# A change to a kernel

A Trainium2 kernel in raw Bass. Each change is traced through the code before it is run; then its result is given, and at the end why.

## The inputs

From the reference program:

~~~python
D_MODEL = 1024
BATCH = 1
SEQ = 256
DEPTH = 2
GRID_W = 64
CTX_LEN = 256
N_MIXERS = 4
EPS = 1e-6
ROPE_THETA = 10000.0
Q_BLOCK = 128
FNET_GROUPS = 8
FNET_GROUP_DIM = D_MODEL // FNET_GROUPS
DIFF_HEAD_DIM = 64
DIFF_HEADS = D_MODEL // (2 * DIFF_HEAD_DIM)
HGRN_EXPAND = 128
HGRN_HEADS = D_MODEL // HGRN_EXPAND
HGRN_HEAD_V = D_MODEL // HGRN_HEADS
HGRN_FORGET_DIM = HGRN_HEADS * HGRN_EXPAND
HGRN_CHUNK = 64
GQA_HEAD_DIM = 128
GQA_Q_HEADS = D_MODEL // GQA_HEAD_DIM
GQA_KV_HEADS = 2
GQA_GROUP = GQA_Q_HEADS // GQA_KV_HEADS
D_FF = -(-8 * D_MODEL // (3 * 256)) * 256
N_FNET_LAYERS = len(range(0, DEPTH, N_MIXERS))
N_DIFF_LAYERS = len(range(1, DEPTH, N_MIXERS))
N_HGRN_LAYERS = len(range(2, DEPTH, N_MIXERS))
N_GQA_LAYERS = len(range(3, DEPTH, N_MIXERS))
DEPTH_2 = 1
N_META = 16
MLA_HEADS = 8
MLA_NOPE = 128
MLA_ROPE = 64
MLA_V = 128
MLA_Q_RANK = 256
MLA_KV_RANK = 256
MLA_WIDTH = MLA_HEADS * MLA_V
ROPE_BASE = 10000.0
NA_HEADS = 16
NA_HEAD_DIM = 64
def setup_inputs(seed=0):
    out = dict(first_inputs(seed))
    for name, value in second_inputs(seed + 1).items():
        if name != "x":
            out[name + "_2"] = value
    return out
def setup_inputs(seed=0):
    import zlib
    import numpy as np
    out = dict(_drawn_inputs(seed))
    spreads = {}
    factors = {'fnet_b_out': 7.473,
     'diff_q_gain': 8.0,
     'diff_k_gain': 8.0,
     'diff_lambda': 2.975,
     'diff_subln_gain': 5.308,
     'norm_w_2': 5.962,
     'q_lat_norm_w_2': 8.0,
     'kv_lat_norm_w_2': 8.0,
     'mla_qn_w_2': 8.0,
     'mla_qpe_w_2': 8.0,
     'mla_kn_w_2': 8.0,
     'mla_kpe_w_2': 8.0,
     'na_q_norm_w_2': 8.0,
     'na_k_norm_w_2': 8.0,
     'na_meta_bias_2': 3.872}
    for name, (base, spread) in spreads.items():
        noise = np.random.default_rng([zlib.crc32(name.encode()), seed]).standard_normal(out[name].shape)
        drawn = base * np.exp(spread * noise) if base else spread * noise
        out[name] = jnp.asarray(drawn.astype(out[name].dtype))
    for name, factor in factors.items():
        out[name] = (out[name] * factor).astype(out[name].dtype)
    return out
~~~

## The kernel

This version passes the check below. Parts that the changes do not touch are left out, as marked.

~~~python
import math
from contextlib import ExitStack
import numpy as np
import concourse.bass as bass
from concourse import mybir
F32 = mybir.dt.float32
F32R = mybir.dt.float32r
ACT = mybir.ActivationFunctionType
ALU = mybir.AluOpType
AX_X = mybir.AxisListType.X
P = 128
D = 1024
KD = D // P
L = 256
# ... lines 15 to 24 left out
N_META = 16
L2 = L + N_META
MLA_HEADS, MLA_NOPE, MLA_ROPE, MLA_V, MLA_RANK = 8, 128, 64, 128, 256
NA_HEADS, NA_DIM, NA_WIN_R, NA_WIN_C = 16, 64, 8, 16
# ... lines 29 to 31 left out
SPLIT_SLOTS = 4
AHEAD = SPLIT_SLOTS
SLAB = 2048
HALF = SLAB // 2
# ... lines 36 to 38 left out
RUN = REL_C * (SLOTS_R - 1) + GRID_W
RUNS_AT = 6400
BIAS_W = N_META + SLOTS_R * GRID_W + N_META
def shape_tables():
    eye = np.eye(P)
    half = np.kron(np.eye(2), np.ones((64, 64)))
# ... lines 45 to 59 left out
    row = np.repeat(np.arange(ROWS, dtype=f32), GRID_W)
# ... lines 61 to 98 left out
    at, out = 0, {}
# ... lines 100 to 104 left out
G = slab_starts()
NAV_G = [G["mix"] + 2 * s for s in range(4)]
UQ_G = [G["mix"] + 1, G["mix"] + 3]
# ... lines 108 to 117 left out
    _group.update(first=len(ADA_SLABS), pairs_before=sum(x["n"] for x in ADA_GROUPS[:_g]))
    for _i, _slot in enumerate(_group["slots"]):
        ADA_SLABS.append(dict(group=_g, p=_i // 2, half=_i % 2, slot=_slot,
                              use=sum(x["slot"] == _slot for x in ADA_SLABS)))
# ... lines 122 to 127 left out
def build(nc, d, out):
    with ExitStack() as ctx:
# ... lines 130 to 133 left out
        ps = ctx.enter_context(nc.psum_tensor("ps", [P, 8, 512], F32))
# ... lines 135 to 137 left out
        HW = L2 + L
        hh = sb("hh", [P, KD, HW], F32R)
        hl = sb("hl", [P, KD, HW], F32R)
# ... lines 141 to 143 left out
        wh = sb("wh", [P, SPLIT_SLOTS, HALF], F32R)
        wl = sb("wl", [P, SPLIT_SLOTS, HALF], F32R)
        big = sb("big", [P, 13824])
        tab = sb("tab", [P, KEPT])
        ex = sb("ex", [P, 2, 2, 512])
        sq = sb("sq", [P, 2, HW])
        rstd = sb("rstd", [P, 2, HW])
        nrm = sb("nrm", [P, 2, HW])
        t1 = sb("t1", [P, L2])
# ... lines 153 to 164 left out
        gb = sb("gb", [P, KD, 2])
        cond = sb("cond", [P, 2 * KD])
        eps_c = sb("eps_c", [P, 1])
        sml = sb("sml", [P, 16])
        nm = sb("nm", [P, 3, 2])
# ... lines 170 to 175 stand in the diff
        for name in list(TABLE_COLS)[:N_KEPT]:
            T[name] = tab[:, at:at + TABLE_COLS[name]]
            at += TABLE_COLS[name]
        def view(at, n, pattern=None, **kw):
            v = big[:, at:at + n]
            return v.rearrange(pattern, **kw) if pattern else v
# ... lines 182 to 204 left out
        def ada_piece(buf):
            return ada_buf[buf // 2][:, buf % 2 * 1024:(buf % 2 + 1) * 1024].rearrange("p (k n) -> p k n", k=2)
        dq = view(0, 2048, "p (h n) -> p h n", h=8)
        dk = view(2048, 4096, "p (h n) -> p h n", h=8)
# ... lines 209 to 215 stand in the diff
        mg = view(9616, 2048, "p (h n) -> p h n", h=8)
        lat32 = ex[:].rearrange("p a b c -> p (a b c)")[:, 0:2 * HW].rearrange("p (k n) -> p k n", k=2)
        nq = view(0, 2048, "p (h n) -> p h n", h=8)
        nkx = view(2048, 8 * (L2 + N_META), "p (h n) -> p h n", h=8)
        ng = view(4352, 2048, "p (h n) -> p h n", h=8)
        runs = view(RUNS_AT, NA_HEADS * RUN, "p (h n) -> p h n", h=NA_HEADS)
        bias = view(RUNS_AT + NA_HEADS * RUN, 4 * BIAS_W, "p (s n) -> p s n", s=4)
        nv_real = view(11664, 2048, "p (t e) -> p t e", t=2)
        assert RUNS_AT + NA_HEADS * RUN + 4 * BIAS_W <= 11664
# ... lines 225 to 230 stand in the diff
            if at < 512:
                return tab[0:N_META, ROTARY_AT + at:ROTARY_AT + at + n]
            return x_ctx_flat[0:N_META, 6 * L + at - 512:6 * L + at - 512 + n]
        def par_of(name, k=0, n=1):
# ... lines 235 to 246 left out
        rounded = sem("half_rounded")
        split = sem("half_split")
# ... lines 249 to 263 left out
        v_ch = sem("dve_chain")
# ... lines 265 to 291 left out
        s_ucp = sem("unit_copied")
        s_urdy = sem("unit_ready")
        s_sc = sem("scores_done")
        s_mx = sem("row_max")
        s_ex = sem("exp_done")
        s_lam = sem("lambda_applied")
        s_w = sem("weights_ready")
        s_tr = sem("weights_turned")
        s_trc = sem("weights_copied")
        s_pv = sem("pv_done")
# ... lines 302 to 304 left out
        s_on = sem("o_scaled")
        s_or = sem("o_rounded")
        s_os = sem("o_split")
# ... lines 308 to 315 left out
        def positive(eng, s, value):
            if type(value) is int and value <= 0:
                return
            eng.wait_ge(s, value)
        def raw_half(at):
            g, half = divmod(at, 2)
            v = raw[:, g % RAW_SLOTS, :]
            if G["ffn0_out"] <= g < G["ffn0_out"] + 11 or G["ffn1_out"] <= g < G["ffn1_out"] + 11 \
                    or g >= G["out2"]:
                return v[:, half * D:(half + 1) * D], D, 1
            if g == G["kpe"]:
                return v[:, half * 256:(half + 1) * 256], 256, 1
# ... lines 328 to 333 stand in the diff
            return v.rearrange("p (k n) -> p k n", k=k) if k > 1 else v
# ... lines 335 to 345 stand in the diff
                         src.rearrange("(k p) n -> p k n", p=P)).then_inc(landed[at % RAW_SLOTS], 16)
        def tile_of(which, at, k, n):
            return which[:, at % SPLIT_SLOTS, 0:k * n].rearrange("p (k n) -> p k n", k=k)
        def product(o, w_hi, w_lo, m_hi, m_lo, first, last, **kw):
            nc.tensor.matmul(o, w_hi, m_hi, start=first, stop=False, **kw)
            nc.tensor.matmul(o, w_hi, m_lo, start=False, stop=False, **kw)
            return nc.tensor.matmul(o, w_lo, m_hi, start=False, stop=last, **kw)
# ... lines 353 to 368 left out
        NORMS = {
# ... lines 370 to 379 left out
        BASE, SPLIT_BASE, at = {}, {}, 0
# ... lines 381 to 432 left out
        def norm_dve(dve, name):
# ... lines 434 to 447 left out
            def shifted(k):
# ... lines 449 to 452 left out
                for _, off, w, _, shift in parts:
                    src = nrm[:, k % 2, at:at + w]
# ... lines 455 to 467 left out
        def squares_added(pool, name):
            n = sum(p[2] for p in NORMS[name][2])
            for k in range(1, N_ADDED):
# ... lines 471 to 476 left out
                nc.gpsimd.tensor_tensor(sq_acc[:, 0:n], first, sq[:, k % 2, 0:n], ALU.add).then_inc(s_added, 1)
# ... lines 478 to 483 left out
                    nc.tensor.matmul(ps[:, bank, 0:b - a], T["ones"], sq_acc[:, a:b], start=True, stop=False)\
# ... lines 485 to 488 left out
                ins = nc.tensor.matmul(ps[:, bank, 0:b - a], T["ones"], sq[:, k % 2, a:b], start=(k == 0),
                                       stop=(k == tiles - 1))
# ... lines 491 to 494 left out
        def unit(kind, q, k, col, cols, width, frees, **kw):
            return dict(kind=kind, q=q, k=k, col=col, cols=cols, w=width, frees=frees, **kw)
        def seg(dst, a, b):
            return (dst, a, b)
        DIFF_UNITS, LAT_UNITS, GATE_UNITS, MLA_UNITS, NA_GATE_UNITS, NA_UNITS = [], [], [], [], [], []
        for h in range(8):
            DIFF_UNITS.append(unit("head", 2 * G["diff_k"] + h, KD, 0, P, NT, 1,
                                   red="half", dim=64, gain="dk", rope=("cos_d", "sin_d", L),
                                   out=[seg(dk[:, h, L:NT], L, NT)], dst=dk[:, h, 0:L]))
        for h in range(8):
            DIFF_UNITS.append(unit("head", 2 * G["diff_q"] + h, KD, 0, P, L, 1,
                                   red="half", dim=64, gain="dq", rope=("cos_d", "sin_d", L), out=[],
                                   dst=dq[:, h, :]))
        for s in range(4):
# ... lines 509 to 533 stand in the diff
                         dst=nv_of(t, s * 256, 256)) for t in range(3)]
        na_v = [na_value_units(s) for s in range(4)]
        MLA_UNITS.append(na_v[0][0])
        for s in range(4):
# ... lines 538 to 546 stand in the diff
        for m in range(8):
            GATE_UNITS.append(unit("silu", 2 * G["gmla"] + m, KD, 0, P, L, 1, dst=mg[:, m, :]))
        for m in range(8):
            NA_UNITS.append(unit("head", 2 * G["naq"] + m, KD, 0, P, L, 1, red="half",
                                 dim=64, gain="naq", rope=None, out=[seg(nq[:, m, :], 0, L)]))
        for m in range(8):
            NA_UNITS.append(unit("head", 2 * G["nak"] + m, KD, 0, P, L2, 1, red="half",
                                 dim=64, gain="nak", rope=None,
# ... lines 555 to 577 left out
        def unit_out(u):
            bank = u["u"] % 3
            if u["kind"] == "token":
                return ps[0:u["w"], bank, 0:u["cols"]]
            return ps[0:u["cols"], bank, 0:u["w"]]
# ... lines 583 to 587 left out
        def unit_start(pe, u, first_of_half):
            if first_of_half:
                pe.wait_ge(split, u["q"] + 1)
            if u["u"] >= 3:
# ... lines 592 to 594 left out
                else:
                    pe.wait_ge(s_ucp, v["c"] + 1)
        def unit_tile(u, k):
            mh, ml = (ah, al) if "src" in u else (hh, hl)
# ... lines 599 to 601 left out
            first, last = k == 0, k == u["k"] - 1
            if u["kind"] == "token":
# ... lines 604 to 611 left out
                        return w[:, at:at + 2, k * P:(k + 1) * P]
                oo = o.rearrange("p (h e) -> p h e", h=2)
                nc.tensor.matmul(oo, mh[:, k, tok], cols(wh), start=first, stop=False)
                nc.tensor.matmul(oo, mh[:, k, tok], cols(wl), start=False, stop=False)
                ins = nc.tensor.matmul(oo, ml[:, k, tok], cols(wh), start=False, stop=last)
# ... lines 617 to 624 stand in the diff
                c = slice(u["col"], u["col"] + u["cols"])
                m = slice(off, off + u["w"])
                ins = product(o, whv[:, k, c], wlv[:, k, c], mh[:, k, m], ml[:, k, m], first, last)
            if last:
                if u["frees"]:
# ... lines 630 to 632 left out
        def units_pe(pe, phase, h_base=None, before=0):
            for i in range(len(phase) + 2):
# ... lines 635 to 652 left out
                if 2 <= i and phase[i - 2].get("rope"):
# ... lines 654 to 657 left out
                    nc.tensor.matmul(ps[0:m, 5 + u["r"] % 2, 0:w], T["rot"][0:m, 0:m],
                                     nrm[0:m, u["h"] % 2, 0:w], start=True, stop=True).then_inc(s_urot, 1)
# ... lines 660 to 666 left out
        def units_act(act, link, phase):
            for i in range(len(phase) + 1):
                if i < len(phase):
                    u = phase[i]
                    unit_done(act, u)
                    if u["kind"] == "head":
                        positive(act, s_usum, u["h"] - 1)
                        nc.scalar.activation(sq[0:u["cols"], u["h"] % 2, 0:u["w"]], unit_out(u),
# ... lines 675 to 681 stand in the diff
                    act.wait_ge(s_usum, u["h"] + 1)
                    positive(act, s_unrm, u["h"])
                    link(nc.scalar.activation(rstd[0:m, 1, 0:w], ps[0:m, 3 + u["h"] % 2, 0:w], ACT.Ln,
                                              bias=eps_c[0:m, 0:1], scale=1.0 / u["dim"]))
                    nc.scalar.activation(rstd[0:m, 0, 0:w], rstd[0:m, 1, 0:w], ACT.Exp,
                                         scale=-0.5).then_inc(s_urs, 1)
                for q in halves_after(phase, i):
                    round_next(act, q)
        def units_dve(dve, link, phase):
            for i in range(len(phase) + 2):
                if 1 <= i <= len(phase) and phase[i - 1]["kind"] == "head":
# ... lines 693 to 697 left out
                    if u["rope"]:
                        w = u["rope"][2]
                        old = [v for v in ROPED if v["h"] == u["h"] - 2]
                        if old:
                            dve.wait_ge(s_urdy, old[0]["r"] + 1)
# ... lines 703 to 708 left out
                if i >= 2 and phase[i - 2].get("rope"):
# ... lines 710 to 712 left out
                    dve.wait_ge(s_unrm, u["h"] + 1)
                    positive(dve, s_urdy, u["r"])
                    tile = nrm[0:m, u["h"] % 2, 0:w]
                    link(nc.vector.tensor_tensor(t1[0:m, 0:w], tile, T[cos][0:m, 0:w], ALU.mult))
# ... lines 717 to 723 stand in the diff
            if done:
                dve.wait_ge(s_urdy, done[-1]["r"] + 1)
        def chunk_plan(keys):
# ... lines 727 to 733 stand in the diff
        for name, a in ATT.items():
            a.update(name=name, steps=2 * a["heads"], s0=step_base, h0=head_base, g0=group_base, m0=map_base)
            a["groups"] = a["heads"] // a["pair"]
            step_base += a["steps"]
            head_base += a["heads"]
            group_base += a["groups"]
# ... lines 740 to 754 stand in the diff
            return ps[:, 6 + f % 2, 0:L]
        def att_pe(pe, a, tail=None):
            for i in range(a["steps"] + 6):
                if i < a["steps"]:
                    h, t = divmod(i, 2)
                    if i >= 2:
                        pe.wait_ge(s_ex, a["m0"] + (i - 1) * a["maps"])
                    for c in range(a["maps"]):
                        pairs = scores_of(a, h, t, c)
                        for j, (w, m) in enumerate(pairs):
                            ins = nc.tensor.matmul(ps[:, score_bank(a, i, c), 0:a["keys"]], w, m,
                                                   start=(j == 0), stop=(j == len(pairs) - 1))
                    ins.then_inc(s_sc, 1)
                if i % 2 == 1 and 0 <= (i - 5) // 2 < a["heads"]:
                    h = (i - 5) // 2
                    f = h // a["pair"]
                    pe.wait_ge(s_trc, a["s0"] + 2 * h + 2)
                    if h % a["pair"] == 0:
                        positive(pe, s_on, a["g0"] + f - 1)
                    part = P // a["pair"]
                    row = h % a["pair"] * part
                    plan = chunk_plan(a["keys"])
                    for j, (_, n) in enumerate(plan):
                        ins = nc.tensor.matmul(o_psum(a, f)[row:row + part, :], values_of(a, h, j, n),
                                               turned(a)[0:n, h % 2, j, :], start=(j == 0), stop=(j == len(plan) - 1))
                    ins.then_inc(s_pv, 1)
                if a["name"] == "diff" and i % 2 == 0 and 0 <= (i - 6) // 2 < a["heads"]:
                    sub_sum(pe, a, (i - 6) // 2)
                if 2 <= i < a["steps"] + 2:
                    j0 = i - 2
                    pe.wait_ge(s_w, a["s0"] + j0 + 1)
                    positive(pe, s_trc, a["s0"] + j0 - 1)
                    for j, (at, n) in enumerate(chunk_plan(a["keys"])):
                        ins = nc.tensor.transpose(ps[0:n, 4 + j0 % 2, j * P:(j + 1) * P],
                                                  a["ex"][:, j0 % a["deep"], 0, at:at + n], T["ident"])
                    ins.then_inc(s_tr, 1)
                if tail:
                    tail(i)
        def sub_sum(pe, a, h):
            pe.wait_ge(s_osq, h + 1)
            nc.tensor.matmul(ps[:, 6 + h % 2, L:2 * L], T["ones"], sq[:, h % 2, 0:L], start=True,
                             stop=True).then_inc(s_osum, 1)
        def att_act(act, link, a):
            diff = a["name"] == "diff"
            for i in range(a["steps"] + 10):
                if i < a["steps"]:
                    for c in range(a["maps"]):
                        act.wait_ge(s_mx, a["s0"] + i + 1)
                        src = ps[:, score_bank(a, i, c), 0:a["keys"]]
                        r = i % a["deep"]
                        if i >= a["deep"]:
                            act.wait_ge(s_tr, a["s0"] + i - a["deep"] + 1)
                        nc.scalar.activation(a["ex"][:, r, c, 0:a["keys"]], src, ACT.Exp,
                                             bias=nm[:, r, c:c + 1],
                                             accum_out=sm[:, r, c:c + 1]).then_inc(s_ex, 1)
                if 2 <= i < a["steps"] + 2:
                    j0 = i - 2
                    h, t = divmod(j0, 2)
                    act.wait_ge(s_tr, a["s0"] + j0 + 1)
                    if h >= 2:
                        act.wait_ge(s_pv, a["h0"] + h - 1)
                    full = [c for c in chunk_plan(a["keys"]) if c[1] == P]
                    ins = nc.scalar.activation(
                        turned(a)[:, h % 2, 0:len(full), t * P:(t + 1) * P],
                        ps[:, 4 + j0 % 2, 0:len(full) * P].rearrange("p (c n) -> p c n", c=len(full)), ACT.Copy)
                    if len(full) < len(chunk_plan(a["keys"])):
                        ins = nc.scalar.activation(turned(a)[0:N_META, h % 2, len(full), t * P:(t + 1) * P],
                                                   ps[0:N_META, 4 + j0 % 2, len(full) * P:(len(full) + 1) * P],
                                                   ACT.Copy)
                    ins.then_inc(s_trc, 1)
                if diff and i % 2 == 1 and 0 <= (i - 5) // 2 < a["heads"]:
                    h = (i - 5) // 2
                    act.wait_ge(s_pv, a["h0"] + h + 1)
                    positive(act, s_osum, h - 1)
                    nc.scalar.activation(sq[:, h % 2, 0:L], o_psum(a, h), ACT.Square).then_inc(s_osq, 1)
                if diff and i % 2 == 0 and 0 <= (i - 6) // 2 < a["heads"]:
                    h = (i - 6) // 2
                    act.wait_ge(s_osum, h + 1)
                    positive(act, s_on, h)
                    link(nc.scalar.activation(rstd[:, 1, 0:L], ps[:, 6 + h % 2, L:2 * L], ACT.Ln, bias=eps_c[:, 0:1],
                                              scale=1.0 / P))
                    nc.scalar.activation(rstd[:, 0, 0:L], rstd[:, 1, 0:L], ACT.Exp, scale=-0.5)\
                        .then_inc(s_ors, 1)
                f, rest = divmod(i - (8 if diff else 2 * a["pair"] + 4), 2 * a["pair"])
# ... lines 839 to 851 stand in the diff
            n, deep, exp = a["keys"], a["deep"], a["ex"]
            def inverse(i):
                dve.wait_ge(s_ex, a["m0"] + (i + 1) * a["maps"])
                return mark(nc.vector.reciprocal(rc[:, i % deep, 0:a["maps"]], sm[:, i % deep, 0:a["maps"]]))
            def weights(i, inverted):
                j = i % deep
                dve.wait_ge(v_ch, inverted)
                if diff:
# ... lines 860 to 864 left out
                    nc.vector.scalar_tensor_tensor(out=exp[:, j, 0, 0:n], in0=exp[:, j, 1, 0:n],
                                                   scalar=rc[:, j, 1:2], in1=exp[:, j, 0, 0:n],
                                                   op0=ALU.mult, op1=ALU.add).then_inc(s_w, 1)
                else:
                    nc.vector.tensor_scalar(exp[:, j, 0, 0:n], exp[:, j, 0, 0:n], rc[:, j, 0:1], None,
                                            ALU.mult).then_inc(s_w, 1)
            for i in range(a["steps"] + 10):
                if i < a["steps"]:
                    dve.wait_ge(s_sc, a["s0"] + i + 1)
                if 1 <= i <= a["steps"] and not diff:
                    inverted = inverse(i - 1)
                if i < a["steps"]:
                    b = score_bank(a, i, 0)
                    nc.vector.tensor_reduce(nm[:, i % deep, 0:a["maps"]], ps[:, b:b + a["maps"], 0:n], AX_X,
                                            ALU.max, negate=True).then_inc(s_mx, 1)
# ... lines 880 to 883 left out
                if diff:
                    if i % 2 == 1 and 0 <= (i - 7) // 2 < a["groups"]:
# ... lines 886 to 888 left out
                        nc.vector.scalar_tensor_tensor(out=nrm[:, f % 2, 0:L], in0=o_psum(a, f),
                                                       scalar=subg[:, 0:1], in1=rstd[:, 0, 0:L],
                                                       op0=ALU.mult, op1=ALU.mult).then_inc(s_on, 1)
                    if i % 2 == 1 and 0 <= (i - 9) // 2 < a["groups"]:
                        o_split(dve, a, (i - 9) // 2)
                else:
                    per = 2 * a["pair"]
                    f, rest = divmod(i - per - 3, per)
                    if rest == 0 and 0 <= f < a["groups"]:
                        dve.wait_ge(s_pv, a["h0"] + a["pair"] * (f + 1))
                        positive(dve, s_os, a["g0"] + f - 1)
                        nc.vector.tensor_tensor(nrm[:, f % 2, 0:L], o_psum(a, f), mg[:, f, :],
                                                ALU.mult).then_inc(s_on, 1)
# ... lines 902 to 907 stand in the diff
            return NA_S0 + 2 * (i + 1)
        def na_pe(pe, tail):
            for i in range(NA_STEPS + 4):
                if i < NA_STEPS:
                    f, t = divmod(i, 2)
                    off = N_META if t == 0 else 0
                    if i >= 2:
                        pe.wait_ge(s_mx, na_max_done(i - 2))
# ... lines 916 to 919 left out
                    ins.then_inc(s_sc, 1)
                if 2 <= i < NA_STEPS + 2:
                    j0 = i - 2
                    main, meta = (0, L) if j0 % 2 == 0 else (N_META, 0)
                    pe.wait_ge(s_w, NA_S0 + j0 + 1)
                    if j0 >= 2:
                        pe.wait_ge(s_trc, NA_S0 + j0 - 1)
# ... lines 927 to 930 left out
                if i % 2 == 0 and 0 <= (i - 4) // 2 < 8:
                    f = (i - 4) // 2
                    pe.wait_ge(s_trc, NA_S0 + 2 * f + 2)
                    if f >= 1:
                        pe.wait_ge(s_on, NA_G0 + f)
# ... lines 936 to 939 left out
                    ins.then_inc(s_pv, 1)
                if 2 <= i < NA_STEPS + 2:
                    if j0 >= 1:
                        pe.wait_ge(s_trc, NA_S0 + j0)
# ... lines 944 to 946 left out
                    ins.then_inc(s_tr, 1)
                tail(i)
        def na_act(act):
            for i in range(NA_STEPS + 5):
                if i < NA_STEPS:
                    for c in range(2):
                        act.wait_ge(s_mx, na_max_done(i) - 1 + c)
                        nc.scalar.activation(ex3[:, i % 3, c, :], ex3[:, i % 3, c, :], ACT.Exp, scale=-1.0,
                                             bias=nm[:, i % 3, c:c + 1],
                                             accum_out=sm[:, i % 3, c:c + 1]).then_inc(s_ex, 1)
                if 2 <= i < NA_STEPS + 2:
                    j0 = i - 2
# ... lines 959 to 1188 left out
        def _(act):
            def link(ins):
                a_count[0] += 1
                ins.then_inc(a_ch, 1)
                act.wait_ge(a_ch, a_count[0])
# ... lines 1194 to 1314 left out
            ffn_out(1, G["ffn1_out"], L, "second")
            units_act(act, link, LAT_UNITS)
            act.wait_ge(s_ucp, LAT_UNITS[-1]["c"] + 1)
            norm_act(act, link, "lat")
# ... lines 1319 to 1325 stand in the diff
            na_act(act)
            round_next(act, 2 * G["out2"], 16)
            act.wait_ge(s_top, 1)
            nc.scalar.activation(big[:, 0:512], ps[:, 0, :], ACT.Copy).then_inc(s_fo, 1)
            act.wait_ge(used, 2 * G["end"])
            nc.scalar.activation(big[:, D:D + 512], ps[:, 2, :], ACT.Copy).then_inc(s_fo, 1)
        @block.vector
        def _(dve):
            def link(ins):
                v_count[0] += 1
                ins.then_inc(v_ch, 1)
                dve.wait_ge(v_ch, v_count[0])
            def mark(ins):
                v_count[0] += 1
                ins.then_inc(v_ch, 1)
                return v_count[0]
# ... lines 1342 to 1361 left out
            def ada_group_out(gi):
# ... lines 1363 to 1365 left out
                nc.vector.tensor_tensor(
# ... lines 1367 to 1369 left out
                    ALU.add).then_inc(s_adav, n)
# ... lines 1371 to 1587 left out
                            act_split(1, k, k, L, 0)
            ffn1_turn(0, q1)
            with dve.Fori(0, 4) as i:
                for t in range(2):
                    ffn1_turn(2 * i + 1 + t, q1 + 4 + 4 * t)
# ... lines 1593 to 1603 stand in the diff
            split_next(dve, 2 * G["out2"], 16)
            dve.wait_ge(s_top, 1)
            nc.vector.tensor_copy(big[:, 512:D], ps[:, 1, :]).then_inc(s_fov, 1)
            dve.wait_ge(used, 2 * G["end"])
            nc.vector.tensor_copy(big[:, D + 512:2 * D], ps[:, 3, :]).then_inc(s_fov, 1)
        @block.tensor
        def _(pe):
            pe.wait_ge(s_rows, 48)
            nc.tensor.transpose(ps[:, 0, 0:N_ADA], rows[0:N_ADA, 0:P], T["ident"][0:N_ADA, 0:N_ADA])
            nc.tensor.transpose(ps[:, 0, N_ADA:N_ADA + N_PAR], rows[0:N_PAR, P:2 * P],
                                T["ident"][0:N_PAR, 0:N_PAR]).then_inc(s_turn, 1)
            pe.wait_ge(s_turn_v, 2)
            for c in range(2):
                ins = nc.tensor.matmul(ps[:, 3 - 2 * c, c:c + 1], T["ones"][64 * c:64 * c + 64, :],
                                       sml[64 * c:64 * c + 64, 0:1], start=True, stop=True)
            ins.then_inc(s_turn, 1)
            def ada_slab(i):
                slab = ADA_SLABS[i]
                group = ADA_GROUPS[slab["group"]]
                first, last = i == group["first"], i == group["end"] - 1
# ... lines 1624 to 1628 left out
                    ins = nc.tensor.matmul(ps[32 * j:32 * j + 32, 6, :], condw[:, 4 * slab["half"] + j, at:at + 32],
                                           ada_slot(slab["slot"])[:, j, :], start=first, stop=last)
# ... lines 1631 to 1850 left out
            pe.wait_ge(s_urdy, 16)
            pe.wait_ge(s_ucp, 16)
            steps = ATT["diff"]["steps"]
            diff_out = [2 * G["diff_out"] + m for m in range(KD)]
            def head_split(k):
                pe.wait_ge(s_os, k + 1)
            def diff_tail(i):
                if i in (steps + 1, steps + 3):
                    pe.wait_ge(s_ex, ATT["diff"]["maps"] * steps)
# ... lines 1860 to 1882 left out
            units_pe(pe, GATE_UNITS, before=1)
            pe.wait_ge(s_h, BASE["lat"] + 2)
            units_pe(pe, MLA_UNITS)
            pe.wait_ge(s_urdy, ROPED[-1]["r"] + 1)
# ... lines 1887 to 1900 stand in the diff
            pe.wait_ge(s_ucp, NA_GATE_UNITS[-1]["c"] + 1)
            def out_half(k):
# ... lines 1903 to 1909 stand in the diff
                            nc.tensor.matmul(ps[:, 2 * t + m // 4, m % 4 * P:(m % 4 + 1) * P],
                                             x_lat[:, m, t * P:(t + 1) * P], T["ident"], start=False,
                                             stop=False, skip_group_check=True)
                for t in range(2):
# ... lines 1914 to 1925 left out
            def na_tail(i):
                if i == NA_STEPS + 1:
                    pe.wait_ge(s_mx, na_max_done(NA_STEPS - 1))
# ... lines 1929 to 1966 left out
~~~

## The check

Each version is built for the chip and then run in the instruction-level simulator with its race detector on. The run must end, and the outputs must be finite and agree with the reference within bounds. A version can fail by a data race, a semaphore race, a deadlock, NaN or inf, wrong values, a read of memory that it has not written, or a refusal by the build. The simulator fills memory that was never written with NaN and refuses most reads of bytes that still belong to an earlier tile.

## Change 1, to the kernel above

~~~diff
--- before.py
+++ after.py
@@ -170,6 +170,8 @@
         sm = sb("sm", [P, 3, 2])
         rc = sb("rc", [P, 3, 2])
         ex3 = ex[:].rearrange("p a b c -> p (a b c)")[:, 0:6 * L2].rearrange("p (s c n) -> p s c n", s=3, c=2)
+        PAIR = L2 + N_META
+        exm = ex[:].rearrange("p a b c -> p (a b c)")[:, 0:3 * 2 * PAIR].rearrange("p (s n) -> p s n", s=3)
         meta_b = sb("meta_b", [P, NA_HEADS * N_META])
         subg = sb("subg", [P, 1])
         T, at = {}, 0
@@ -209,7 +211,7 @@
         dv = view(6144, 4096, "p (t e) -> p t e", t=4)
         exd = view(10240, 3072, "p (s c n) -> p s c n", s=3, c=2)
         qn = view(0, 2048, "p (h n) -> p h n", h=8)
-        qp = view(2048, 2048, "p (h n) -> p h n", h=8)
+        qp = view(2048, 1024, "p (f n) -> p f n", f=4)
         kn = view(4096, 8 * L2, "p (h n) -> p h n", h=8)
         kp = view(6272, L2)
         mv = view(6544, 3072, "p (t e) -> p t e", t=3)
@@ -225,6 +227,8 @@
         x_ctx_flat = x_ctx[:].rearrange("p k n -> p (k n)")
         wT = x_ctx_flat.rearrange("p (s c n) -> p s c n", s=2, c=4)
         wT3 = x_ctx_flat[:, 0:6 * L].rearrange("p (s c n) -> p s c n", s=2, c=3)
+        wT2 = x_ctx_flat[:, 0:4 * L].rearrange("p (c j n) -> p c j n", c=2, j=2)
+        wTm = x_ctx_flat[0:32 + N_META, 4 * L:5 * L]
         def nv_of(t, at, n):
             if t < 2:
                 return nv_real[:, t, at:at + n]
@@ -328,6 +332,19 @@
             k, n = (2, 768) if g in UQ_G else (2, 1024) if g in UKV_G else (KD, 256)
             v = v[:, 0:k * n].rearrange("p (k n) -> p k n", k=k)[:, :, half * n // 2:(half + 1) * n // 2]
             return v, k * n // 2, k
+        def half_parts(at):
+            v = raw_half(at)[0]
+            g = at // 2
+            if g == G["kpe"]:
+                v = v.rearrange("p (k n) -> p k n", k=4)
+                pair = bass.AP(tensor=v.tensor, offset=v.offset, ap=[v.ap[0], v.ap[1], [0, 2], v.ap[2]])
+                return [(pair, lambda w: w[:, at % SPLIT_SLOTS, 0:512].rearrange("p (k c n) -> p k c n", k=4, c=2))]
+            if g in UQ_G:
+                heads = v.rearrange("p k (h n) -> p k h n", h=2)
+                return [(heads[:, :, :, a:b], lambda w, a=a, b=b: w[:, at % SPLIT_SLOTS, 0:768]
+                         .rearrange("p (k n) -> p k n", k=2)[:, :, 2 * a:2 * b]
+                         .rearrange("p k (h n) -> p k h n", h=2)) for a, b in ((0, MLA_NOPE), (MLA_NOPE, MLA_NOPE + MLA_ROPE))]
+            return [(v, lambda w: split_half(w, at))]
         def split_half(which, at):
             _, n, k = raw_half(at)
             v = which[:, at % SPLIT_SLOTS, 0:n]
@@ -335,11 +352,14 @@
         def round_half(act, q, at):
             act.wait_ge(landed[at // 2 % RAW_SLOTS], 2 * (q - at) + 16 * (at // 2 // RAW_SLOTS + 1))
             positive(act, used, q - SPLIT_SLOTS + 1)
-            nc.scalar.activation(split_half(wh, at), raw_half(at)[0], ACT.Copy).then_inc(rounded, 1)
+            for v, place in half_parts(at):
+                ins = nc.scalar.activation(place(wh), v, ACT.Copy)
+            ins.then_inc(rounded, 1)
         def split_low(dve, q, at):
             dve.wait_ge(rounded, q + 1)
-            nc.vector.tensor_tensor(split_half(wl, at), raw_half(at)[0], split_half(wh, at).bitcast(F32),
-                                    ALU.subtract).then_inc(split, 1)
+            for v, place in half_parts(at):
+                ins = nc.vector.tensor_tensor(place(wl), v, place(wh).bitcast(F32), ALU.subtract)
+            ins.then_inc(split, 1)
         def load_slab(sp, g, at, src, k, n):
             positive(sp, split, 2 * (g - RAW_SLOTS + 1))
             sp.dma_start(raw[:, at % RAW_SLOTS, 0:k * n].rearrange("p (k n) -> p k n", k=k),
@@ -509,25 +529,31 @@
             for t in range(4):
                 DIFF_UNITS.append(unit("token", 2 * (G["diff_v"] + s) + 1, KD, 0, 256, P, 2 * (t == 3), tok=t * P,
                                        dst=dv[:, t, s * 256:(s + 1) * 256]))
-        LAT_UNITS.append(unit("head", 2 * G["kpe"] + 1, KD, 0, MLA_ROPE, L2, 2, red="ones", dim=64,
-                              gain="kpe", rope=("cos_m", "sin_m", L2), out=[], dst=kp[0:MLA_ROPE, :]))
+        LAT_UNITS.append(unit("head", 2 * G["kpe"] + 1, KD, 0, P, L2, 2, red="half", dim=64,
+                              gain="kpe", rope=("cos_m", "sin_m", L2), out=[],
+                              dst=[(slice(0, 64), slice(0, L2), kp[0:64, :]),
+                                   (slice(64, P), slice(0, L), kp[64:P, N_META:L2]),
+                                   (slice(64, P), slice(L, L2), kp[64:P, 0:N_META])]))
         for m in range(2):
             LAT_UNITS.append(unit("copy", 2 * G["lat"] + m, KD, 0, P, L, 1, dst=lat32[:, m, 0:L]))
         for m in range(2):
             LAT_UNITS.append(unit("copy", 2 * G["lat"] + 2 + m, KD, 0, P, L2, 1, dst=lat32[:, m, L:HW]))
         hd = MLA_NOPE + MLA_ROPE
-        def query_units(h):
-            q = 2 * UQ_G[h // 4] + h // 2 % 2
-            return [unit("head", q, 2, h % 2 * hd, P, L, 0, red="ones", dim=128, gain="qn", rope=None,
-                         out=[seg(qn[:, h, :], 0, L)], src=0),
-                    unit("head", q, 2, h % 2 * hd + P, MLA_ROPE, L, h % 2, red="ones", dim=64, gain="qpe",
-                         rope=("cos_m", "sin_m", L), out=[], dst=qp[0:MLA_ROPE, h, :], src=0)]
+        def query_units(f):
+            q = 2 * UQ_G[f // 2] + f % 2
+            return [unit("head", q, 2, j * MLA_NOPE, P, L, 0, red="ones", dim=128, gain="qn", rope=None,
+                         out=[seg(qn[:, 2 * f + j, :], 0, L)], src=0) for j in range(2)] + \
+                   [unit("head", q, 2, 2 * MLA_NOPE, P, L, 1, red="half", dim=64, gain="qpe",
+                         rope=("cos_m", "sin_m", L), out=[], dst=qp[:, f, :], src=0)]
         def key_value_units(h2):
             q = 2 * UKV_G[h2 // 2] + h2 % 2
             keys = [unit("head", q, 2, j * 256, P, L2, 0, red="ones", dim=128, gain="kn", rope=None,
-                         out=[seg(kn[:, 2 * h2 + j, :], 0, L2)], src=L) for j in range(2)]
+                         out=[seg(kn[:, 2 * h2 + j, :], 0, L2)] if j == 0 else
+                         [seg(kn[:, 2 * h2 + j, 0:N_META], L, L2), seg(kn[:, 2 * h2 + j, N_META:L2], 0, L)],
+                         src=L) for j in range(2)]
             values = [unit("token", q, 2, None, 256, P if t < 2 else N_META, int(t == 2), tok=L + t * P, src=L,
-                           dst=mv[0:(P if t < 2 else N_META), t, h2 * 256:(h2 + 1) * 256]) for t in range(3)]
+                           dst=mv[:, t, h2 * 256:(h2 + 1) * 256] if t < 2 else
+                           [mv[32 * c:32 * c + N_META, 2, (2 * h2 + c) * P:(2 * h2 + c + 1) * P] for c in range(2)]) for t in range(3)]
             return keys + values
         def na_value_units(s):
             return [unit("token", 2 * NAV_G[s] + 1, KD, 0, 256, P if t < 2 else N_META, 2 * (t == 2), tok=t * P,
@@ -538,9 +564,8 @@
             second, third = na_v[s][1:]
             ahead = [na_v[s + 1][0]] if s < 3 else []
             if s < 2:
-                a = query_units(4 * s) + query_units(4 * s + 1)
-                b = query_units(4 * s + 2) + query_units(4 * s + 3)
-                MLA_UNITS += a[:1] + [second] + a[1:3] + [third] + a[3:] + b[:3] + ahead + b[3:]
+                a, b = query_units(2 * s), query_units(2 * s + 1)
+                MLA_UNITS += a[:1] + [second] + a[1:2] + [third] + a[2:] + b[:2] + ahead + b[2:]
             else:
                 a, b = key_value_units(2 * s - 4), key_value_units(2 * s - 3)
                 MLA_UNITS += a[:1] + [second] + a[1:2] + [third] + a[2:] + b[:3] + ahead + b[3:]
@@ -617,8 +642,8 @@
             elif q == 2 * G["kpe"] + 1:
                 at = q - 1 + k // 4
                 m = slice(off, off + u["w"])
-                ins = product(o, tile_of(wh, at, 4, MLA_ROPE)[:, k % 4, :],
-                              tile_of(wl, at, 4, MLA_ROPE)[:, k % 4, :], mh[:, k, m], ml[:, k, m], first, last)
+                ins = product(o, tile_of(wh, at, 4, P)[:, k % 4, :], tile_of(wl, at, 4, P)[:, k % 4, :],
+                              mh[:, k, m], ml[:, k, m], first, last)
             else:
                 n = P if u["k"] == KD else (384 if q // 2 in UQ_G else 512)
                 whv, wlv = tile_of(wh, q, u["k"], n), tile_of(wl, q, u["k"], n)
@@ -675,7 +700,12 @@
                                              ACT.Square).then_inc(s_usq, 1)
                     else:
                         f = ACT.Silu if u["kind"] == "silu" else ACT.Copy
-                        nc.scalar.activation(u["dst"], unit_out(u), f).then_inc(s_ucp, 1)
+                        if type(u["dst"]) is list:
+                            for c, place in enumerate(u["dst"]):
+                                ins = nc.scalar.activation(place, unit_out(u)[:, c * P:(c + 1) * P], f)
+                        else:
+                            ins = nc.scalar.activation(u["dst"], unit_out(u), f)
+                        ins.then_inc(s_ucp, 1)
                 if i >= 1 and phase[i - 1]["kind"] == "head":
                     u = phase[i - 1]
                     m, w = u["cols"], u["w"]
@@ -717,7 +747,9 @@
                     dve.wait_ge(s_urot, u["r"] + 1)
                     link(nc.vector.tensor_tensor(tile, ps[0:m, 5 + u["r"] % 2, 0:w], T[sin][0:m, 0:w],
                                                  ALU.mult))
-                    nc.vector.tensor_tensor(u["dst"], t1[0:m, 0:w], tile, ALU.add).then_inc(s_urdy, 1)
+                    for r, n, place in u["dst"] if type(u["dst"]) is list else [(slice(0, m), slice(0, w), u["dst"])]:
+                        ins = nc.vector.tensor_tensor(place, t1[r, n], tile[r, n], ALU.add)
+                    ins.then_inc(s_urdy, 1)
                 for q in halves_after(phase, i):
                     split_next(dve, q)
             done = [u for u in phase if u.get("rope")]
@@ -727,7 +759,7 @@
             return [(a, min(P, keys - a)) for a in range(0, keys, P)]
         ATT = {
             "diff": dict(heads=8, maps=2, keys=NT, scale=DIFF_DIM ** -0.5, pair=1, deep=3, ex=exd),
-            "mla": dict(heads=8, maps=1, keys=L2, scale=(MLA_NOPE + MLA_ROPE) ** -0.5, pair=1, deep=2, ex=ex),
+            "mla": dict(heads=4, maps=2, keys=L2, scale=(MLA_NOPE + MLA_ROPE) ** -0.5, pair=1),
             "na": dict(heads=8, maps=2, keys=L2, scale=NA_DIM ** -0.5, pair=1),
         }
         step_base = head_base = group_base = map_base = 0
@@ -740,15 +772,12 @@
             map_base += a["maps"] * a["steps"]
         def scores_of(a, h, t, c):
             q = slice(t * P, (t + 1) * P)
-            if a["name"] == "diff":
-                r = slice(64 * c, 64 * c + 64)
-                return [(dq[r, h, q], dk[r, h, :])]
-            return [(qn[:, h, q], kn[:, h, :]), (qp[0:MLA_ROPE, h, q], kp[0:MLA_ROPE, :])]
+            r = slice(64 * c, 64 * c + 64)
+            return [(dq[r, h, q], dk[r, h, :])]
         def values_of(a, h, j, n):
-            v = dv if a["name"] == "diff" else mv
-            return v[0:n, j, h * P:(h + 1) * P]
+            return dv[0:n, j, h * P:(h + 1) * P]
         def turned(a):
-            return wT if a["name"] == "diff" else wT3
+            return wT
         def score_bank(a, i, c):
             return (i % 2) * a["maps"] + c
         def o_psum(a, f):
@@ -839,13 +868,17 @@
                 if rest == 0 and 0 <= f < a["groups"]:
                     o_round(act, a, f)
         def o_out(a, f, which):
-            return which[:, f, L2:L2 + L] if a["name"] == "mla" else which[:, f, 0:L]
+            return which[:, 2 * f:2 * f + 2, L2:L2 + L] if a["name"] == "mla" else which[:, f, 0:L]
+        def o_scaled(a, f):
+            if a["name"] == "mla":
+                return nrm[:, f % 2, 0:2 * L].rearrange("p (c n) -> p c n", c=2)
+            return nrm[:, f % 2, 0:L]
         def o_round(act, a, f):
             act.wait_ge(s_on, a["g0"] + f + 1)
-            nc.scalar.activation(o_out(a, f, hh), nrm[:, f % 2, 0:L], ACT.Copy).then_inc(s_or, 1)
+            nc.scalar.activation(o_out(a, f, hh), o_scaled(a, f), ACT.Copy).then_inc(s_or, 1)
         def o_split(dve, a, f):
             dve.wait_ge(s_or, a["g0"] + f + 1)
-            nc.vector.tensor_tensor(o_out(a, f, hl), nrm[:, f % 2, 0:L], o_out(a, f, hh).bitcast(F32),
+            nc.vector.tensor_tensor(o_out(a, f, hl), o_scaled(a, f), o_out(a, f, hh).bitcast(F32),
                                     ALU.subtract).then_inc(s_os, 1)
         def att_dve(dve, link, mark, a):
             diff = a["name"] == "diff"
@@ -902,6 +935,97 @@
                     f, rest = divmod(i - per - 5, per)
                     if rest == 0 and 0 <= f < a["groups"]:
                         o_split(dve, a, f)
+        A_MLA = ATT["mla"]
+        MLA_STEPS, MLA_S0, MLA_M0, MLA_G0, MLA_H0 = (A_MLA[x] for x in ("steps", "s0", "m0", "g0", "h0"))
+        def mla_pe(pe, tail):
+            for i in range(MLA_STEPS + 4):
+                if i < MLA_STEPS:
+                    f, t = divmod(i, 2)
+                    q = slice(t * P, (t + 1) * P)
+                    if i >= 2:
+                        pe.wait_ge(s_ex, MLA_M0 + 2 * (i - 1))
+                    for c in range(2):
+                        nc.tensor.matmul(ps[:, (i % 2) * 2 + c, 0:L2], qn[:, 2 * f + c, q], kn[:, 2 * f + c, :],
+                                         start=True, stop=False)
+                    for c in range(2):
+                        r = slice(64 * c, 64 * c + 64)
+                        ins = nc.tensor.matmul(ps[:, (i % 2) * 2 + c, 0:L2], qp[r, f, q], kp[r, :],
+                                               start=False, stop=True)
+                    ins.then_inc(s_sc, 1)
+                if 2 <= i < MLA_STEPS + 2:
+                    j0 = i - 2
+                    pe.wait_ge(s_w, MLA_S0 + j0 + 1)
+                    if j0 >= 2:
+                        pe.wait_ge(s_trc, MLA_S0 + j0 - 1)
+                    for c in range(2):
+                        for j in range(2):
+                            at = c * (PAIR + N_META) + j * P
+                            nc.tensor.transpose(ps[:, 4 + j0 % 2, (2 * c + j) * P:(2 * c + j + 1) * P],
+                                                exm[:, j0 % 3, at:at + P], T["ident"])
+                if i % 2 == 0 and 0 <= (i - 4) // 2 < 4:
+                    f = (i - 4) // 2
+                    pe.wait_ge(s_trc, MLA_S0 + 2 * f + 2)
+                    if f >= 1:
+                        pe.wait_ge(s_on, MLA_G0 + f)
+                    for c in range(2):
+                        o, head = ps[:, 6, c * L:(c + 1) * L], slice((2 * f + c) * P, (2 * f + c + 1) * P)
+                        for j in range(2):
+                            nc.tensor.matmul(o, mv[:, j, head], wT2[:, c, j, :],
+                                             start=(j == 0), stop=False)
+                        ins = nc.tensor.matmul(o, mv[0:32 + N_META, 2, head], wTm, start=False, stop=True)
+                    ins.then_inc(s_pv, 1)
+                if 2 <= i < MLA_STEPS + 2:
+                    if j0 >= 1:
+                        pe.wait_ge(s_trc, MLA_S0 + j0)
+                    nc.tensor.transpose(ps[0:32 + N_META, 7, 0:P], exm[:, j0 % 3, L:L2 + 2 * N_META], T["ident"])\
+                        .then_inc(s_tr, 1)
+                tail(i)
+        def mla_act(act):
+            for i in range(MLA_STEPS + 5):
+                if i < MLA_STEPS:
+                    act.wait_ge(s_mx, MLA_S0 + i + 1)
+                    if i >= 3:
+                        act.wait_ge(s_tr, MLA_S0 + i - 2)
+                    for c in range(2):
+                        nc.scalar.activation(exm[:, i % 3, c * PAIR:c * PAIR + L2], ps[:, (i % 2) * 2 + c, 0:L2],
+                                             ACT.Exp, bias=nm[:, i % 3, c:c + 1],
+                                             accum_out=sm[:, i % 3, c:c + 1]).then_inc(s_ex, 1)
+                if 2 <= i < MLA_STEPS + 2:
+                    j0 = i - 2
+                    f, t = divmod(j0, 2)
+                    act.wait_ge(s_tr, MLA_S0 + j0 + 1)
+                    if f >= 1:
+                        act.wait_ge(s_pv, MLA_H0 + f)
+                    nc.scalar.activation(wT2[:, :, :, t * P:(t + 1) * P],
+                                         ps[:, 4 + j0 % 2, :].rearrange("p (c j n) -> p c j n", c=2, j=2), ACT.Copy)
+                    nc.scalar.activation(wTm[:, t * P:(t + 1) * P], ps[0:32 + N_META, 7, 0:P],
+                                         ACT.Copy).then_inc(s_trc, 1)
+                if i % 2 == 0 and 0 <= (i - 6) // 2 < 4:
+                    o_round(act, A_MLA, (i - 6) // 2)
+        def mla_dve(dve, link, mark):
+            for r in range(3):
+                link(nc.vector.memset(exm[:, r, L2:PAIR], 0.0))
+            for i in range(MLA_STEPS + 6):
+                if i < MLA_STEPS:
+                    dve.wait_ge(s_sc, MLA_S0 + i + 1)
+                    b = (i % 2) * 2
+                    nc.vector.tensor_reduce(nm[:, i % 3, 0:2], ps[:, b:b + 2, 0:L2], AX_X, ALU.max,
+                                            negate=True).then_inc(s_mx, 1)
+                if 1 <= i <= MLA_STEPS:
+                    j = i - 1
+                    dve.wait_ge(s_ex, MLA_M0 + 2 * i)
+                    dve.wait_ge(v_ch, mark(nc.vector.reciprocal(rc[:, j % 3, 0:2], sm[:, j % 3, 0:2])))
+                    w = exm[:, j % 3, :].rearrange("p (c n) -> p c n", c=2)[:, :, 0:L2]
+                    nc.vector.tensor_tensor(w, w, bass.AP(tensor=rc, offset=2 * (j % 3), ap=[[6, P], [1, 2], [0, L2]]),
+                                            ALU.mult).then_inc(s_w, 1)
+                if i % 2 == 1 and 0 <= (i - 5) // 2 < 4:
+                    f = (i - 5) // 2
+                    dve.wait_ge(s_pv, MLA_H0 + f + 1)
+                    positive(dve, s_os, MLA_G0 + f - 1)
+                    nc.vector.tensor_tensor(o_scaled(A_MLA, f), ps[:, 6, :].rearrange("p (c n) -> p c n", c=2),
+                                            mg[:, 2 * f:2 * f + 2, :], ALU.mult).then_inc(s_on, 1)
+                if i % 2 == 1 and 0 <= (i - 7) // 2 < 4:
+                    o_split(dve, A_MLA, (i - 7) // 2)
         A_NA = ATT["na"]
         NA_STEPS, NA_S0, NA_M0, NA_G0, NA_H0 = A_NA["steps"], A_NA["s0"], A_NA["m0"], A_NA["g0"], A_NA["h0"]
         def na_max_done(i):
@@ -1319,7 +1443,7 @@
             units_act(act, link, GATE_UNITS)
             exp_and_ln()
             units_act(act, link, MLA_UNITS)
-            att_act(act, link, ATT["mla"])
+            mla_act(act)
             units_act(act, link, NA_GATE_UNITS)
             exp_and_ln()
             units_act(act, link, NA_UNITS)
@@ -1593,11 +1717,12 @@
             for t in (9, 10):
                 ffn1_turn(t, q1 + 4 * t)
             ffn_out(1, G["ffn1_out"], L, "second")
+            link(nc.vector.memset(mv[0:32 + N_META, 2, :], 0.0))
             units_dve(dve, link, LAT_UNITS)
             norm_dve(dve, "lat")
             units_dve(dve, link, GATE_UNITS)
             units_dve(dve, link, MLA_UNITS)
-            att_dve(dve, link, mark, ATT["mla"])
+            mla_dve(dve, link, mark)
             units_dve(dve, link, NA_GATE_UNITS)
             units_dve(dve, link, NA_UNITS)
             na_dve(dve, mark)
@@ -1887,14 +2012,13 @@
             pe.wait_ge(s_unrm, max(u["h"] for u in MLA_UNITS if u["kind"] == "head") + 1)
             pe.wait_ge(s_ucp, max(u["c"] for u in MLA_UNITS if "c" in u) + 1)
             def mla_tail(i):
-                a = ATT["mla"]
-                if a["steps"] <= i < a["steps"] + 3:
-                    pe.wait_ge(s_ex, a["m0"] + a["steps"])
-                    u = NA_GATE_UNITS[i - a["steps"]]
+                if MLA_STEPS <= i < MLA_STEPS + 3:
+                    pe.wait_ge(s_ex, MLA_M0 + 2 * MLA_STEPS)
+                    u = NA_GATE_UNITS[i - MLA_STEPS]
                     unit_start(pe, u, True)
                     for k in range(KD):
                         unit_tile(u, k)
-            att_pe(pe, ATT["mla"], mla_tail)
+            mla_pe(pe, mla_tail)
             units_pe(pe, NA_GATE_UNITS, before=3)
             units_pe(pe, NA_UNITS)
             pe.wait_ge(s_unrm, max(u["h"] for u in NA_UNITS if u["kind"] == "head") + 1)
@@ -1903,7 +2027,7 @@
                 q = 2 * G["out2"] + k
                 pe.wait_ge(split, q + 1)
                 if k >= 8:
-                    pe.wait_ge(s_os, 16 + k - 8 + 1)
+                    pe.wait_ge(s_os, NA_G0 + k - 8 + 1)
                 if k == 1:
                     for t in range(2):
                         for m in range(KD):
~~~

### Trace

1. Hunks in order.
- `exm`: `ex` viewed as 3 slots of `2*PAIR` = 576 words, `PAIR` = 288.
- `qp`: `big` 2048..3072, four head pairs.
- `wT2` (`x_ctx_flat` 0..1024), `wTm` (rows 0:48, 1024..1280).
- `half_parts`, `round_half`, `split_low`: kpe weights duplicated to 128 columns, UQ halves regrouped; `rounded`, `split` incremented on the last instruction.
- Units: kpe unit 128 wide, `kp[64:P]` keys rotated; three query units per pair; odd `kn` rotated; meta values to rows `32*c`.
- `unit_tile`: kpe tile width P.
- `units_act`, `units_dve`: list destinations; `s_ucp`, `s_urdy` once each.
- `ATT["mla"]`: 4 heads, 2 maps; helpers serve diff only; `o_out`, `o_scaled` two heads wide.
- `mla_pe`, `mla_act`, `mla_dve`: banks 0-3 scores, 4-5 and 7 transposes, 6 output; `s_sc`, `s_mx`, `s_ex`, `s_w`, `s_tr`, `s_trc`, `s_pv`, `s_on`, `s_os`.
- Call sites, a memset of `mv[0:48, 2, :]`, `mla_tail`, the `s_os` count in `out_half`.

2. Do the views fit? `exm` needs 1728 of 2048 words. `o_scaled` needs 512 of `HW` = 528. `mv[:, 2, :]` ends at 9616, where `mg` starts. `wTm` ends at 1280, below `6 * L` = 1536 where `nv_of` keeps meta values. All fit.

3. Weights. The kpe half is 256 words, `[4, 64]`; the step-0 dimension gives `[4, 2, 64]` = 512 words, read back as `tile_of(wh, at, 4, P)`. A UQ half is `[2, 384]`: nope parts land at 0:256, rope parts at 256:384. The query units take columns 0, 128 and 256, matching. `q = 2*UQ_G[f//2] + f%2` holds heads 2f, 2f+1. The two copies write disjoint columns; the ScalarE and VectorE queues are FIFO, and `split_low` starts behind `rounded`.

4. Key order per map. c=0: latent 0:256, meta 256:272. c=1: meta 0:16, latent 16:272, in both `kn` (odd head) and `kp[64:P]`. In `exm`, map 0 is at 0:272 and map 1 at 288:560, so meta keys at 288:304 and latent from 304. The transposes use `c * (PAIR + N_META)` = 304: correct. The meta transpose reads 256:304: rows 0:16 map 0, rows 16:32 the zeroed 272:288, rows 32:48 map 1. `mv[0:48, 2, head]` holds values in rows 0:16 for the even head and 32:48 for the odd, zero elsewhere. The product picks the right rows. Whether the `kpe`/`qpe` gains and `cos_m`, `sin_m`, `T["rot"]` are valid on partitions 64:128 lies in lines left out.

5. Accumulation. Scores use one bank per map, `start=True` first. The two rope matmuls come from different row tiles and write different banks. In bank 6, group c=0 ends before c=1's `start=(j == 0)`, which clears bits and not data, per the Trainium skill, "PSUM — Partial Sum Buffer". No sum is lost.

6. Counters. `MLA_S0` = 16, `MLA_M0` = 32, `MLA_G0` = `MLA_H0` = 8, `NA_G0` = 12. `s_os` reaches 12 after MLA, so `out_half` at k=8 waits for 13, the first NA group.

7. Score banks. PE step 2 waits `s_ex >= 34`, both exps of step 0; those follow `s_mx >= 17`, so the max read is over too. Step 7 waits 44, step 5's exps. Exp of step 3 reuses slot 0 behind `s_tr >= 17`, which follows `s_w >= 17`, so `sm`, `rc` and `exm` readers are finished. The max of step 3 overwrites `nm` slot 0 after the VectorE wait `s_ex >= 36` at i=2.

8. Transposes and `wT2`. At i=2 bank 4 and bank 7 are written. At i=4 (j0=2) bank 4 is rewritten behind `s_trc >= 17`; PV f=0 waits `s_trc >= 18`; bank 7 waits `MLA_S0 + j0` = 18. The copy of j0=2 overwrites `wT2` behind `s_pv >= 9`, given by PV f=0 at PE i=4, which precedes that step's `s_tr` increment to 19. No cycle. Last trip: PV f=3 at i=10 waits `s_trc >= 24`, the final value.

9. Bank 6 and `nrm`. PV f=1 at PE i=6 waits `s_on >= 9`, given at VectorE i=5 after `s_sc >= 22`, `s_ex >= 42`, `s_pv >= 9`. ScalarE reaches exp of step 4 before `o_round` at i=6, so this resolves. Scale f=2 at i=9 waits `s_os >= 9`, split f=0 at i=7. Scale f=3 at i=11 and split f=3 at i=13, inside `range(14)`. Rounds run at i=6..12 of `range(13)`. `o_out` writes columns 272:528 only, apart from the gate units' 0:256.

10. Memset of the `exm` gaps. Words 272:288, 848:864, 1424:1440 of `ex`; `lat32` covers 0:1056, read in the "lat" norm, which ScalarE finishes before MLA units that VectorE waits on. The transpose reading the gap follows `s_w`, later on VectorE than the linked memsets. Ordered.

11. Memset of `mv[0:48, 2, :]`, words 8592:9616 of `big`. Does something still read those bytes? They overlap `dv`, long finished, and possibly feed-forward buffers defined in lines left out. It stands after `ffn_out(1, ...)` on VectorE, which evacuates that layer's matmuls; the body is left out. Are the ScalarE meta copies ordered after it? They come in `MLA_UNITS`, behind `pe.wait_ge(s_h, BASE["lat"] + 2)`; VectorE work of `LAT_UNITS` follows the `link`. The increment of `s_h` is left out, but earlier head units wait on `s_unrm`, a later VectorE count. Ordered on the printed lines.

12. New operands. The rope add reads `t1[64:128]` and `tile[64:128]`, same start quadrant. The meta copy reads PSUM partitions 0:16 and writes SBUF partitions 32:48, a quadrant start; whether ScalarE may shift partitions, the Trainium skill does not say. The `rc` pattern `[[6, P], [1, 2], [0, L2]]` steps one row of 6 words in dim 0.

13. Unit order with `frees`. `a[2]` and `b[2]` come last for their halves and free one each, as before. With fewer head units, `nrm` slots alternate by `h`, and the rope wait on `h - 2` is computed from `ROPED`. The removed `att_*` calls take their waits along; steps 7-9 find replacements. One difference: the first PV write to bank 6 and the first write to bank 7 carry no `s_on` wait; `pe.wait_ge(s_urdy, ROPED[-1]["r"] + 1)` covers the rotary reads of banks 5-6. NA's first use of banks 6-7 has no printed wait on MLA's last `s_on`, but NA units wait on `s_unrm`, which VectorE gives after `mla_dve`.

14. No printed line leads to a fault. Among the open points are the gains and tables on partitions 64:128 (wrong values) and the early `mv` memset (race), both resting on omitted lines. The riskiest printed access is the overwrite of `wT2`/`wTm` while PV may read them, closed by `act.wait_ge(s_pv, MLA_H0 + f)`. The version is expected to pass.

Verdict before the run: it passes the check (chance of passing: 66 in 100).

### Result

The version passed the check. It also gave the right result on a Trainium2 chip.

## Why change 1 passed

A near version failed with a data race:

~~~text
PsumBankConflict: PSUM bank conflict (core 0): PE WRITE(ps) and the earlier PE WRITE(ps) both use PSUM bank 6, partitions 0-31, and nothing orders them: the earlier instruction is PE instruction #5603 and engine PE is only synchronized with PE instructions through #5592. PSUM collision: two Tensor Engine matmuls from different row tiles (stationary operands at SBUF partitions 0 and 32, tiling mode 32x128) write the same PSUM bank quadrant (partitions 0-127 and 0-127) without ordering. The PE array runs different row tiles of one tiling mode concurrently; on trn2 this is NRT error 1004 (PSUM_COLLISION) at 4 or more fp32 columns per matmul and silently wrong sums at 1-2 columns.
[cut]
~~~

From that version to this one:

~~~diff
--- before.py
+++ after.py
@@ -554,5 +554,5 @@
             values = [unit("token", q, 2, None, 256, P if t < 2 else N_META, int(t == 2), tok=L + t * P, src=L,
                            dst=mv[:, t, h2 * 256:(h2 + 1) * 256] if t < 2 else
-                           [mv[32 * c:32 * c + N_META, 2, h2 * P:(h2 + 1) * P] for c in range(2)]) for t in range(3)]
+                           [mv[32 * c:32 * c + N_META, 2, (2 * h2 + c) * P:(2 * h2 + c + 1) * P] for c in range(2)]) for t in range(3)]
             return keys + values
         def na_value_units(s):
@@ -969,9 +969,9 @@
                         pe.wait_ge(s_on, MLA_G0 + f)
                     for c in range(2):
-                        o, r = ps[:, 6, c * L:(c + 1) * L], slice(32 * c, 32 * c + N_META)
+                        o, head = ps[:, 6, c * L:(c + 1) * L], slice((2 * f + c) * P, (2 * f + c + 1) * P)
                         for j in range(2):
-                            nc.tensor.matmul(o, mv[:, j, (2 * f + c) * P:(2 * f + c + 1) * P], wT2[:, c, j, :],
+                            nc.tensor.matmul(o, mv[:, j, head], wT2[:, c, j, :],
                                              start=(j == 0), stop=False)
-                        ins = nc.tensor.matmul(o, mv[r, 2, f * P:(f + 1) * P], wTm[r, :], start=False, stop=True)
+                        ins = nc.tensor.matmul(o, mv[0:32 + N_META, 2, head], wTm, start=False, stop=True)
                     ins.then_inc(s_pv, 1)
                 if 2 <= i < MLA_STEPS + 2:
@@ -1718,4 +1718,5 @@
                 ffn1_turn(t, q1 + 4 * t)
             ffn_out(1, G["ffn1_out"], L, "second")
+            link(nc.vector.memset(mv[0:32 + N_META, 2, :], 0.0))
             units_dve(dve, link, LAT_UNITS)
             norm_dve(dve, "lat")
~~~

The easiest place to break is PSUM bank 6 in `mla_pe`, where both heads of a pair accumulate: `ps[:, 6, c * L:(c + 1) * L]`, with no wait between c=0 and c=1.

The rule comes from the message and the Trainium skill, "PSUM — Partial Sum Buffer": TensorE writes from different row tiles of one tiling mode must not use one bank quadrant unordered, even at different columns.

The near version closed each head with `mv[r, 2, ...]` and `wTm[r, :]`, where `r = slice(32 * c, 32 * c + N_META)`. These operands start at partitions 0 and 32 and span 16 rows, matching the message's "partitions 0 and 32, tiling mode 32x128". #5603 is likely the c=0 meta matmul. Whether the pair would overlap on a chip, with two 128-row matmuls between them, is not run.

This version uses `mv[0:32 + N_META, 2, head]` and the whole `wTm`, so both start at partition 0, in one row tile. The sum stays right because each head has its own columns, `(2 * h2 + c) * P`, and `memset(mv[0:32 + N_META, 2, :], 0.0)` zeroes the rows that meet the other head's weights. Dropping the memset is not run.

The rope score matmuls still start at partitions 0 and 64, but write separate banks, `(i % 2) * 2 + c`.

The trace in hindsight. Step 4 showed that the 48-row operand with zeroed rows gives each head its own meta term. Step 5 applied the row-tile rule to the rope matmuls, but tested bank 6 only for accumulation bits and did not state that all its matmuls start at partition 0, which is the real protection. Step 14 therefore named the `wT2`/`wTm` overwrite as the riskiest access.



Steps 4, 10, 11 and 13 rested on left-out lines. The correct result on the chip settles the tables and gains on partitions 64:128 and the ScalarE copy from partitions 0:16 to 32:48. The race detector flagged nothing at the early `mv` memset.

To carry over. When a change packs two heads into one PSUM bank, list the start partition and row count of the operands of every matmul that writes that bank. Matmuls from different row tiles of one tiling mode must not write one bank quadrant without a wait or an explicit drain between them, and where operands are padded to a shared start, the padding of one of them must be zeroed and that of the other written with finite values before the first read.
